# A change to a kernel

A Trainium2 kernel in raw Bass. Each change is traced through the code before it is run; then its result is given, and at the end why.

## The inputs

From the reference program:

~~~python
D_MODEL = 1024
BATCH = 1
SEQ = 256
DEPTH = 2
CHUNK = 64
D_MIX = D_MODEL
POOL_WINDOWS = (2, 4, 8, 16)
N_POOL_GROUPS = len(POOL_WINDOWS)
D_POOL = D_MIX // 4
POOL_GC = D_POOL // N_POOL_GROUPS
D_SGU = D_MIX // 2
SGU_HEADS = 4
SGU_HD = D_SGU // SGU_HEADS
SGU_BLOCK = 128
D_CONV = D_MIX - D_POOL - D_SGU
CONV_W = 3
D_IN = D_POOL + 2 * D_SGU + 3 * D_CONV
SPLITS = (D_POOL, D_POOL + D_SGU, D_POOL + 2 * D_SGU, D_POOL + 2 * D_SGU + D_CONV, D_POOL + 2 * D_SGU + 2 * D_CONV)
D_FF = (7 * D_MODEL) // 2
N_EXPERTS = 8
TOP_K = 2
N_DENSE = (DEPTH + 1) // 2
N_MOE = DEPTH // 2
EPS = 1e-6
Q_BLOCK = 128
D_MIX_2 = D_MODEL
N_HEADS = 8
QK_NOPE = 64
QK_ROPE = 32
QK_DIM = QK_NOPE + QK_ROPE
V_DIM = 64
Q_LORA = 384
KV_LORA = 256
ATTN_W = N_HEADS * V_DIM
CONV_W_2 = D_MIX_2 - ATTN_W
CONV_K = 31
D_FF_2 = 2816
ROPE_THETA = 10000.0
IN_COLS = Q_LORA + KV_LORA + QK_ROPE + 2 * CONV_W_2
_drawn_inputs = setup_inputs
def setup_inputs(seed=0):
    out = dict(first_inputs(seed))
    for name, value in second_inputs(seed + 1).items():
        if name != "x":
            out[name + "_2"] = value
    return out
def setup_inputs(seed=0):
    import zlib
    import numpy as np
    out = dict(_drawn_inputs(seed))
    spreads = {}
    factors = {'sgu_ln_b': 2.846,
     'router_b': 3.614,
     'ffn1_norm_2': 4.349,
     'mix_norm_2': 4.208,
     'q_latent_norm_2': 8.0,
     'kv_latent_norm_2': 8.0,
     'q_norm_2': 8.0,
     'k_norm_2': 8.0,
     'conv_ln_g_2': 4.111,
     'conv_ln_b_2': 4.411,
     'ffn2_norm_2': 5.109}
    for name, (base, spread) in spreads.items():
        noise = np.random.default_rng([zlib.crc32(name.encode()), seed]).standard_normal(out[name].shape)
        drawn = base * np.exp(spread * noise) if base else spread * noise
        out[name] = __import__('jax').numpy.asarray(drawn.astype(out[name].dtype))
    for name, factor in factors.items():
        out[name] = (out[name] * factor).astype(out[name].dtype)
    return out
~~~

## The kernel

This version passes the check below. Parts that the changes do not touch are left out, as marked.

~~~python
from contextlib import ExitStack
import numpy as np
import concourse.bass as bass
from concourse import mybir
F32 = mybir.dt.float32
F32R = mybir.dt.float32r
I32 = mybir.dt.int32
ACT = mybir.ActivationFunctionType
ALU = mybir.AluOpType
AX = mybir.AxisListType.X
P = 128
T = 256
TT = T // P
# ... lines 14 to 28 left out
NH, QK, NOPE, ROPE, VD = 8, 96, 64, 32, 64
QL, KVL = 384, 256
CK = 31
CK_V = 15
CPAD = CK - 1
# ... lines 34 to 51 left out
GATED = (0, 1, 2, 9)
# ... lines 53 to 63 left out
def plan():
    stages = []
    at = dict(B=0, S=0, M=0, W=0, F=0)
# ... lines 67 to 109 left out
def build(nc, A, rope, hide, g_rows, y_rows, out):
    stages = plan()
    with ExitStack() as ctx:
# ... lines 113 to 123 left out
        diag = nc.alloc_sbuf_tensor_at("diag", [P, CK - CK_V, P], F32, offset=nc.sbuf_base)
# ... lines 125 to 134 left out
        ident = sb("ident", [P, P])
        ones = sb("ones", [P, P])
        before = sb("before", [P, P])
        slots = sb("slots", [P, P])
        zeros = sb("zeros", [P, 512], F32R)
        earlier = sb("earlier", [P, NE, NE])
# ... lines 141 to 143 left out
        rbc = sb("rbc", [P, T])
# ... lines 145 to 166 left out
        hvar = sb("hvar", [P, 2, TT, NH])
        hstd = sb("hstd", [P, 2, TT, NH])
# ... lines 169 to 236 left out
        upad = s3("upad", [P, 4, CPAD + T])
        acc = s3("acc", [P, 4, T])
        at_p = base + s3.at
        latsq = nc.alloc_sbuf_tensor_at("latsq", [P, 5, T], F32, offset=at_p)
# ... lines 241 to 256 left out
        banks = ctx.enter_context(nc.psum_tensor("banks", [P, 8, 512], F32))
        bank = [banks[:, i, :] for i in range(8)]
# ... lines 259 to 263 left out
        R_BANK = 5
# ... lines 265 to 285 left out
        main = Ring("")
# ... lines 287 to 305 left out
        chain = sem("chain")
# ... lines 307 to 310 left out
        def ev(name):
            if name not in E:
                E[name] = sem(name)
            return E[name]
# ... lines 315 to 335 left out
        def col(name, i, n=1):
            tile, at = where[name]
# ... lines 338 to 357 left out
        GATE_BANKS = (0, 1, 3, 4)
        KEYS = QK + 2
        Y_BANKS = (4, 0, 1, 5)
        CAT_BANKS, C_BANKS = (4, 0), (6, 1)
# ... lines 362 to 451 left out
        def _(sp):
            for st in stages:
# ... lines 454 to 459 left out
                elif k == "mix2":
                    at = 0
# ... lines 462 to 483 left out
        def act_hi(act, S, c, i, n=PIECE):
# ... lines 485 to 488 left out
        def act_hi_half(act, c, part_no):
            n = PIECE // 2
            if part_no == 0:
                act.wait_ge(main.raw_full[c % RING], 16 * (c // RING + 1))
                act.wait_ge(main.multiplied, split_back(main, c, HRING) + 1)
            ins = nc.scalar.copy(hi[:, hslot(main, c), part_no * n:part_no * n + n],
                                 raw[:, c % RING, part_no * n:part_no * n + n])
            if part_no:
                ins.then_inc(main.hi_done, 1)
# ... lines 498 to 501 left out
        def act_round_h(act, S, t, turned0=0, high=hh):
# ... lines 503 to 521 left out
        def act_ffn(act, st):
            B, n, S0, F0 = st["B"], st["n"], st["S"], st["F"]
            def gate(j, c, i):
                act.wait_ge(main.multiplied, c + 1 + 6 * i)
                act.wait_ge(main.hf_done, S0 + j)
                nc.scalar.copy(part[:, :, :], banks[:, GATE2:GATE2 + 2, T:2 * T]).then_inc(part_done, 1)
                act_hi(act, main, c + 3, i)
                act.wait_ge(gsum_done, F0 + j + 1)
                nc.scalar.activation(sg[:, :, :], gsum[:, :, :], ACT.Silu).then_inc(main.sg_done, 1)
# ... lines 531 to 569 left out
        def act_root(dst, src, n, add=None):
            return nc.scalar.activation(dst, src, ACT.Sqrt, scale=1.0 / n, bias=eps[:, :] if add is None else add)
        def act_norm(act, st):
# ... lines 573 to 595 left out
            if post:
# ... lines 597 to 603 left out
                act_root(std[:, 2:4], ssq[:, 0:2], D).then_inc(ev("post_std"), 1)
                act.wait_ge(ev("post_var"), post["layer"] + 1)
                act.wait_ge(ev("post_ssq"), TT * (post["layer"] + 1))
                for t in range(TT):
                    act_root(std[:, t:t + 1], ssq[:, 2 + t:3 + t], D, rstd[:, 4 + t:5 + t]).then_inc(std_done, 1)
# ... lines 609 to 613 left out
            act_root(std[:, 0:2], ssq[:, 0:2], D).then_inc(std_done, TT)
        def act_last_norm(act):
            nc.scalar.preload_act_table(ACT.Sqrt)
            M = len(real)
            def square(dst, src, at):
                nc.scalar.activation(dst, src, ACT.Square, accum_out=ssq[:, at:at + 1]).then_inc(ssq_done, 1)
# ... lines 620 to 627 left out
            act_root(std[:, 0:1], ssq[:, 0:1], D).then_inc(std_done, 1)
# ... lines 629 to 637 left out
            act_root(std[:, 1:2], ssq[:, 2:3], D, var[:, 0:1]).then_inc(std_done, 1)
# ... lines 639 to 642 left out
        def act_gathered(act, S, e, halves=(0, 1), halves_of_rows=False):
# ... lines 644 to 715 left out
        def act_mix1(act, st):
# ... lines 717 to 731 left out
            def turned_y(dst, chunks, n):
                for i, k in enumerate(chunks):
# ... lines 734 to 738 left out
            act_root(by_group(std)[:, :, ::2], by_group(ssq)[:, :, ::2], DP).then_inc(ev("y_std"), 1)
            act_hi(act, main, B + 7, 0)
            act.wait_ge(ev("v_var"), l + 1)
            act_root(std[:, 2:4], rstd[:, 4:6], 1).then_inc(ev("v_std"), 1)
# ... lines 743 to 752 left out
            act_root(by_group(std)[:, :, 1], by_group(ssq)[:, :, 1], DS).then_inc(ev("y_std"), 1)
            turned_y(lambda k: xh[:, k, :], MIDDLE, 2)
            act_hi(act, main, B + 11, 0)
        def act_mix2(act, st):
            B, l = st["B"], st["layer"]
            nc.scalar.preload_act_table(ACT.Sigmoid)
# ... lines 759 to 763 left out
            def gated(c):
                act.wait_ge(ev("gate_out"), 8 * l + 2 * c + 1)
                nc.scalar.activation(acc[:, c, :], acc[:, c, :], ACT.Sigmoid).then_inc(ev("gate_act"), 1)
                first_tap(c)
            def gated_tanh(c):
                act.wait_ge(ev("gate_out"), 8 * l + 2 * c + 1)
                nc.scalar.activation(acc[:, c, :], acc[:, c, :], ACT.Tanh, scale=0.5).then_inc(ev("gate_act"), 1)
            def first_tap(c):
                act.wait_ge(ev("gate_out"), 8 * l + 2 * c + 2)
                nc.scalar.activation(acc[:, c, :], upad[:, c, 0:T], ACT.Identity, scale=col(("cw2", l), c),
# ... lines 774 to 776 left out
            def latent(c, b, half, gain):
                nc.scalar.activation(latT[:, c, :], bank[b][:, half * T:half * T + T], ACT.Copy,
                                     scale=gain).then_inc(ev("lat_out"), 1)
            def squared(c, b, half):
                nc.scalar.activation(latsq[:, c, :], bank[b][:, half * T:half * T + T],
                                     ACT.Square).then_inc(ev("lat_out"), 1)
# ... lines 783 to 795 left out
            nc.scalar.copy(peT[0:ROPE, :], bank[7][0:ROPE, T:2 * T]).then_inc(ev("lat_out"), 1)
            squared(2, 7, 0)
            nc.scalar.preload_act_table(ACT.Sqrt)
            def head_squares(b, d, g, t, h):
                for i in range(4):
                    ins = nc.scalar.activation(junk[:, 0, 128 * i:128 * i + d], bank[b][:, i * (P if g else QK):
                                               i * (P if g else QK) + d], ACT.Square,
                                               accum_out=sums[:, g, t, 4 * h + i:4 * h + i + 1])
                ins.then_inc(ev("head_sq"), 1)
            for n, (h, t) in enumerate(HALVES):
# ... lines 806 to 812 left out
                if n == 1:
                    act.wait_ge(ev("mix2_var"), 4 * l + 1)
                    act_root(std[:, 2:6], var[:, 2:6], 1).then_inc(ev("mix2_std"), 1)
            act.wait_ge(ev("mix2_var"), 4 * l + 2)
            act_root(hstd[:, 1], hvar[:, 1], QK).then_inc(ev("mix2_std"), 1)
            for n, (h, t) in enumerate(HALVES):
# ... lines 819 to 821 left out
            def q_copy(n):
                h, t = HALVES[n]
                nc.scalar.copy(qk[:, t, 4 * h:4 * h + 4, :], bank[Q_BANKS[t][h]][:, 0:4 * QK].rearrange(
                    "p (h d) -> p h d", h=4)).then_inc(ev("q_out"), 1)
            def q_squares(n):
                h, t = HALVES[n]
                act.wait_ge(ev("head_sq"), 8 * l + 4 + n)
                head_squares(Q_BANKS[t][h], QK, 0, t, h)
# ... lines 830 to 837 left out
            q_squares(2)
            q_squares(3)
            for g in range(4):
# ... lines 841 to 853 stand in the diff
                    act.wait_ge(ev("neg_max"), 8 * l + h + 1)
                    if h >= 2:
                        act.wait_ge(ev("prob_turned"), 8 * l + h - 1)
                    for t in range(TT):
                        c0, c1 = (0, P) if t == 0 else (P, 3 * P)
                        nc.scalar.activation(prob[:, h % 2, c0:c1], bank[h % 2][:, c0:c1], ACT.Exp,
                                             bias=negm[:, 2 * h + t:2 * h + t + 1], scale=prq[:, t, h:h + 1],
                                             accum_out=psum_p[:, t * NH + h:t * NH + h + 1]).then_inc(ev("exp_out"), 1)
                if i >= 1:
                    h = i - 1
                    act.wait_ge(ev("prob_turned"), 8 * l + h + 1)
# ... lines 865 to 882 stand in the diff
            nc.scalar.preload_act_table(ACT.Silu)
            for b in range(2):
                act.wait_ge(ev("cat_turned"), 4 * l + 3 + b)
                for i in range(2):
                    c = 2 * b + i
                    nc.scalar.activation(acc[:, c, :], bank[b][:, i * T:i * T + T], ACT.Silu,
                                         scale=col(("clg", l), c), bias=col(("clb", l), c)).then_inc(achain, 1)
                act.wait_ge(achain, 4 * l + 2 * b + 2)
                nc.scalar.copy(xh[:, 4 + 2 * b:6 + 2 * b, :], acc[:, 2 * b:2 * b + 2, :]).then_inc(ev("cath_out"), 1)
            act_hi(act, main, B + 13, 0)
        @block.scalar
        def _(act):
# ... lines 895 to 897 left out
            nc.scalar.preload_act_table(ACT.Sqrt)
# ... lines 899 to 903 left out
            for st in real:
# ... lines 905 to 915 left out
                elif k == "moe":
# ... lines 917 to 921 left out
                    nc.scalar.preload_act_table(ACT.Exp)
                    act.wait_ge(ev("shifted"), 1)
                    nc.scalar.activation(ex[:], ex[:], ACT.Exp).then_inc(ev("ex_out"), 1)
# ... lines 925 to 937 left out
                if k == "moe":
                    nc.scalar.preload_act_table(ACT.Sqrt)
# ... lines 940 to 943 left out
        def pe_cols(pe, S, c, i, bk, w, by_blocks=None):
# ... lines 945 to 957 left out
        def pe_cols_part(pe, c, bk, parts):
            r, hr = c % RING, hslot(main, c)
            for n in parts:
                s, k = n // KD, n % KD
                o, a = bank[bk][:, s * T:(s + 1) * T], k * FW + s * P
                pe.matmul(o, hi[:, hr, a:a + P], xh[:, k, :], start=(k == 0), stop=False, skip_group_check=True)
                pe.matmul(o, hi[:, hr, a:a + P], xl[:, k, :], start=False, stop=False, skip_group_check=True)
                mm = pe.matmul(o, lo[:, r, a:a + P], xh[:, k, :], start=False, stop=(k == KD - 1),
                               skip_group_check=True)
            return mm
# ... lines 968 to 987 left out
        def pe_toks(pe, S, c, bk, cn, ks=range(KD), x0=0, out0=0, stride=256, first=True, last=True, c0=0, row=None,
                    nt=TT):
            r, hr, row = c % RING, hslot(S, c), row or cn
            for t in range(nt):
                o = bank[bk[t]][:, t * stride:t * stride + cn]
                for n, k in enumerate(ks):
# ... lines 994 to 1024 left out
        def pe_turn_x(pe, M, half):
            if M:
                pe.wait_ge(x_done, 4 * (M - 1) + 2 * half + 2)
            for k in range(4 * half, 4 * half + 4):
                for t in range(TT):
                    mm = pe.transpose(bank[TURN[k // 2]][:, k % 2 * T + t * P:k % 2 * T + t * P + P],
                                      x[:, t, k * P:k * P + P], ident[:, :])
# ... lines 1032 to 1053 left out
        def pe_rows(pe, S, c, i, ah, al, nt, first=False, last=False, between=None):
# ... lines 1055 to 1073 left out
        def pe_wide(pe, S, c, i, bk, free, second=None):
# ... lines 1075 to 1090 left out
        def pe_gate(pe, S, c, i, t, second=None):
# ... lines 1092 to 1100 left out
        def pe_wide_rows(pe, S, c, i, first=False, last=False, high=hh, low=hl, between=None):
# ... lines 1102 to 1165 left out
        def pe_gather(pe, S, e, turn=None, first=False):
# ... lines 1167 to 1200 left out
        def pe_experts(pe, S, st):
# ... lines 1202 to 1234 left out
            def expert(e, last):
# ... lines 1236 to 1240 left out
                if spreads:
# ... lines 1242 to 1245 left out
                    for t in range(TT):
                        mm = pe.transpose(bank[5][:, t * P:t * P + P], pick[:, t, :].bitcast(F32), ident[:, :])
                    mm.then_inc(S.pick_turned, 1)
                def turns():
# ... lines 1250 to 1253 left out
                    for k in range(KD):
                        mm = pe.transpose(bank[4 + k // 4][:, k % 4 * P:k % 4 * P + P], gs[:, k * P:k * P + P], ident[:, :])
# ... lines 1256 to 1299 left out
        def pe_mix1(pe, st):
            B, l = st["B"], st["layer"]
            for m in range(8):
# ... lines 1303 to 1325 left out
                if m == 3:
                    pe.wait_ge(ev("group_in"), 2 * l + 2)
                    for t in range(TT):
                        for c in range(2):
                            mm = pe.transpose(bank[7][:, t * 256 + c * P:t * 256 + c * P + P],
                                              zc[:, c, t * P:t * P + P], ident[:, :])
# ... lines 1332 to 1359 left out
        def pe_mix2(pe, st):
            B, l = st["B"], st["layer"]
            for m in range(3):
                if m == 0:
                    pe_cols_first(pe, st, B, GATE_BANKS[0]).then_inc(main.multiplied, 1)
                    pe_turn_r(pe, st)
                else:
                    pe_cols(pe, main, B + m, 0, GATE_BANKS[m], T,
# ... lines 1368 to 1371 left out
                for s in range(2):
                    mm = pe_whole_cols(pe, B + m, FW, s * P, P, bank[b][:, s * T:s * T + T])
                mm.then_inc(main.multiplied, 1)
# ... lines 1375 to 1380 stand in the diff
            r = (B + 6) % RING
            for n, (h, t) in enumerate(HALVES):
                if n == 3:
                    pe.wait_ge(ev("gate_out"), 8 * l + 6)
                for k in range(2):
# ... lines 1386 to 1399 stand in the diff
                    mm.then_inc(ev("lat_stat"), 1)
            pe_raw_wait(pe, B + 7)
            pe_raw_wait(pe, B + 8)
            pe.wait_ge(ev("lat_out"), 11 * (l + 1))
            for n, (h, t) in enumerate(HALVES):
                if n == 3:
                    pe.wait_ge(ev("small_read"), l + 1)
                for k in range(3):
                    at = (k * NH * QK if k < 2 else 0) + h * 4 * QK
                    mm = pe.matmul(bank[Q_BANKS[t][h]][:, 0:4 * QK], latT[:, k, t * P:t * P + P],
                                   raw[:, (B + (7 if k < 2 else 8)) % RING, at:at + 4 * QK], start=(k == 0), stop=(k == 2))
# ... lines 1411 to 1416 left out
            for g in range(4):
                for h in range(2):
                    for t in range(TT):
                        mm = pe.transpose(bank[g][0:QK, h * T + t * P:h * T + t * P + P], qk[:, t, NH + 2 * g + h, :],
                                          ident[:, :])
# ... lines 1422 to 1428 stand in the diff
                if g >= 2:
                    pe.wait_ge(ev("qkT_out"), 8 * l + g + 1)
                for h in range(2):
                    for t in range(TT):
# ... lines 1433 to 1440 stand in the diff
                    if h % 2 == 0:
                        pe.wait_ge(ev("qkT_out"), 8 * l + 4 + h // 2 + 1)
                    if h >= 2:
                        pe.wait_ge(ev("exp_out"), 16 * l + 2 * (h - 1))
                    b = bank[h % 2]
# ... lines 1446 to 1451 stand in the diff
                    if h >= 2:
                        pe.wait_ge(ev("probT_out"), 8 * l + h - 1)
                    else:
                        pe.wait_ge(ev("qkT_out"), 8 * l + 7 + h)
                    for b in range(3):
                        mm = pe.transpose(bank[2 + h % 2][:, b * P:b * P + P], prob[:, h % 2, b * P:b * P + P],
                                          ident[:, :])
# ... lines 1459 to 1462 left out
                if i >= 2:
                    h = i - 2
                    pe.wait_ge(ev("probT_out"), 8 * l + h + 1)
                    o, at = bank[6 + h // 4], h % 4 * VD
                    pe.matmul(o[:, at:at + VD], probT[:, h % 2, 0:P], v2[:, 0, h, :], start=True, stop=True)
# ... lines 1468 to 1492 stand in the diff
            pe.wait_ge(ev("catl_out"), 4 * l + 1)
            pe_rows(pe, main, B + 10, 0, xh[:, 0:2, :], xl[:, 0:2, :], TT, first=True, between=turn_att)
# ... lines 1495 to 1500 left out
        def pe_router(pe, M):
# ... lines 1502 to 1518 left out
            pe.matmul(bank[7][:, NE:2 * NE], ones[:, :], sel[:, 0, :], start=True, stop=False)
            pe.matmul(bank[7][:, NE:2 * NE], before[:, :], sel[:, 1, :], start=False, stop=True)\
              .then_inc(ev("count_out"), 1)
            pe.matmul(bank[2][:, 0:NE], ones[:, :], sel[:, 0, :], start=True, stop=False)
            pe.matmul(bank[2][:, 0:NE], ones[:, :], sel[:, 1, :], start=False, stop=True)\
# ... lines 1524 to 1558 left out
        def _(pool):
            g = nc.gpsimd
            n = 0
            def link(ins):
                nonlocal n
                n += 1
                ins.then_inc(pchain, 1)
                pool.wait_ge(pchain, n)
            def load_gain(q):
                pool.dma_start(gains[:, :], wide_gains[q].partition_broadcast(P)).then_inc(gain_in, 16)
            link(g.memset(ident[:], 0.0))
            g.affine_select(out=ident[:], in_=ident[:], compare_op=ALU.not_equal, fill=1.0, base=0,
# ... lines 1571 to 1573 left out
            link(g.memset(ones[:], 1.0))
            link(g.memset(poolw[:], 0.0))
            g.affine_select(out=before[:], in_=ones[:], compare_op=ALU.is_gt, fill=0.0, base=0,
# ... lines 1577 to 1579 left out
            g.affine_select(out=earlier[:], in_=ones[:, 0:NE * NE].rearrange("p (e j) -> p e j", e=NE),
# ... lines 1581 to 1631 left out
            for l in range(2):
# ... lines 1633 to 1636 left out
                for k in range(CK_V, CK):
                    g.tensor_scalar(diag[:, k - CK_V, :], ident[:, :], col(("cw2", l), 4 * k + 3), None,
                                    ALU.mult).then_inc(ev("diag_made"), 1)
                pool.wait_ge(main.multiplied, st["B"] + 9)
                pool.dma_start(qkT[QK:KEYS, :, :], hide).then_inc(ev("mask_in"), 16)
        @block.vector
        def _(dve):
            v = nc.vector
            count = [0]
            def note(ins):
                count[0] += 1
                ins.then_inc(chain, 1)
            def settle():
                dve.wait_ge(chain, count[0])
            def link(ins):
                note(ins)
                settle()
# ... lines 1654 to 1700 left out
            def gate_sum(f):
                dve.wait_ge(part_done, 2 * f + 1)
                v.tensor_tensor(gsum[:, :, :], both(GATE2), part[:, :, :], ALU.add).then_inc(gsum_made, 1)
            def ffn(st):
                B, n, S0, F0 = st["B"], st["n"], st["S"], st["F"]
                def gate(j, summed=False):
                    if not summed:
                        gate_sum(F0 + j)
                    dve.wait_ge(gsum_made, F0 + j + 1)
                    v.tensor_tensor(gsum[:, :, :], gsum[:, :, :], rbc_over(2), ALU.mult).then_inc(gsum_done, 1)
# ... lines 1711 to 1713 left out
                def up(j):
                    dve.wait_ge(part_done, 2 * F0 + 2 * j + 2)
                    dve.wait_ge(main.hl_done, S0 + j)
                    v.tensor_tensor(hf[:, :, :], both(UP2), part[:, :, :], ALU.add).then_inc(usum_made, 1)
# ... lines 1718 to 1766 left out
            def join(st, factor, end):
                nxt = after(st)
                for n, (h, t) in enumerate(quarters(st)):
# ... lines 1770 to 1778 left out
                    v.scalar_tensor_tensor(xs, bank[DOWN[2 * t + h]][:, :], factor, xs, ALU.mult,
                                           ALU.add).then_inc(x_done, 1)
# ... lines 1781 to 1790 left out
            def norm(st):
# ... lines 1792 to 1798 left out
                if post:
                    dve.wait_ge(ssq_done, TT * M + TT)
                    v.tensor_scalar(rstd[:, 4:6], ssq[:, 0:2], EPS / D, EPS * EPS, ALU.mult,
                                    ALU.add).then_inc(ev("post_var"), 1)
# ... lines 1803 to 1823 left out
                v.tensor_copy(rbc[:, :], bank[R_BANK][:, 0:T]).then_inc(rbc_done, 1)
# ... lines 1825 to 1847 left out
            def mix1(st):
# ... lines 1849 to 1876 left out
                for k in range(1, CW):
                    for c in range(2):
                        ins = v.scalar_tensor_tensor(zc[:, c, :], zpad[:, c, k:k + T], col(("cw", l), 2 * k + c),
# ... lines 1880 to 1893 left out
                for t in range(TT):
                    ins = v.tensor_tensor(y1[:, t, DP + DS:D], gb[:, t, :], bank[7][:, t * 256:t * 256 + 256], ALU.mult)
# ... lines 1896 to 1933 left out
                for t in range(TT):
                    v.tensor_tensor(vn[:, t, :], vn[:, t, :], lnb[:, :], ALU.add).then_inc(ev("vn_out"), 1)
# ... lines 1936 to 1940 left out
                for t in range(TT):
                    for h in range(SH):
                        ins = v.scalar_tensor_tensor(y1[:, t, DP + h * P:DP + h * P + P], bank[t][:, h * P:h * P + P],
# ... lines 1944 to 2003 left out
            def rows_of():
                at, fits = big[:, :, 0:NE], big[:, :, NE:2 * NE]
# ... lines 2006 to 2014 left out
                settle()
                for k in range(2):
                    for n, of in enumerate((row_sum, gate_of)):
                        note(v.tensor_reduce(of[:, k, :], big2[:, :, (2 * k + n) * NE:(2 * k + n + 1) * NE], AX, ALU.add))
                settle()
                v.tensor_scalar(row_of[:, :, :], row_sum[:, :, :], float(NE * P), None, ALU.add).then_inc(ev("rows_known"), 1)
# ... lines 2021 to 2034 left out
            def experts(S, st, pass_):
# ... lines 2036 to 2049 left out
                def add(e, b):
                    dve.wait_ge(S.spread, 4 * (e if S is again else 0) + b + 1)
                    xs = x[:, b // 2, b % 2 * 512:b % 2 * 512 + 512]
                    v.scalar_tensor_tensor(xs, bank[(4, 5, 6, 4)[b]][:, :], gates[:, b // 2, bass.ds(e, 1)], xs,
                                           ALU.mult, ALU.add).then_inc(S.added, 1)
                def add_rows(k, t):
                    if not (k or t):
                        dve.wait_ge(ev("rows_moved"), 2 * 16 * 2 * TT)
                    elif t == 0:
                        settle()
                    note(v.scalar_tensor_tensor(x[:, t, :], yg[:, k, t, :], gate_of[:, k, t:t + 1], x[:, t, :],
                                                ALU.mult, ALU.add))
                def expert(e, last):
# ... lines 2063 to 2098 left out
                    if last:
                        for b in range(4):
                            add(e, b)
                        return
                    lo_piece(S, B + 3, i1)
                    wide_of(S, st, e + 1)(1, 1, 0, (lambda b: add(e, b)) if spreads else None,
# ... lines 2105 to 2113 left out
            def last_results(done):
                settle()
# ... lines 2116 to 2119 left out
                for b, (h, t) in enumerate(HALVES):
                    dve.wait_ge(main.spread, b + 1)
                    xs = half_of(x, h, t)
                    v.scalar_tensor_tensor(xs, bank[LAST_BANKS[b]][:, :], gates[:, t, NE - 1:NE], xs, ALU.mult,
                                           ALU.add).then_inc(done, 1)
            def mix2(st):
                B, l = st["B"], st["layer"]
                half = ROPE // 2
                note(v.memset(upad[:, :, 0:CPAD], 0.0))
                note(v.tensor_tensor(qkg[:, l, 1, 0:NOPE], qkg[:, l, 1, 0:NOPE], qkg[:, l, 0, 0:NOPE], ALU.mult))
                for g, n in enumerate((QL, KVL)):
                    note(v.scalar_tensor_tensor(r2t[:, g, :], rstd[:, 0:2], 1.0 / n, rstd[:, 0:2], ALU.mult, ALU.mult))
                done, tap_at, ready, end = [1] * 4, [0] * 4, [0, 1, 2], (CK, CK, CK, CK_V)
                def conv(n, chunks):
                    for _ in range(n):
                        left = [c for c in chunks if done[c] < end[c]]
                        if not left:
                            return
                        c = min(left, key=lambda c: tap_at[c])
                        k = done[c]
                        if k == 1:
                            dve.wait_ge(ev("gate_act"), 8 * l + 2 * c + 2)
                        else:
                            dve.wait_ge(chain, tap_at[c])
                        note(v.scalar_tensor_tensor(acc[:, c, :], upad[:, c, k:k + T], col(("cw2", l), 4 * k + c),
                                                    acc[:, c, :], ALU.mult, ALU.add))
                        done[c], tap_at[c] = k + 1, count[0]
                def soft(ins):
                    note(ins)
                    n = count[0]
                    conv(1, ready)
                    dve.wait_ge(chain, n)
                def gate(c):
                    dve.wait_ge(main.multiplied, B + GATED[c] + 1)
                    v.tensor_tensor(acc[:, c, :], bank[GATE_BANKS[c]][:, 0:T], rbc[:, :],
                                    ALU.mult).then_inc(ev("gate_out"), 1)
                def value(c):
                    v.tensor_tensor(upad[:, c, CPAD:], acc[:, c, :], bank[GATE_BANKS[c]][:, T:2 * T],
                                    ALU.mult).then_inc(ev("gate_out"), 1)
                def gated(c):
                    gate(c)
                    conv(2, range(c))
# ... lines 2162 to 2170 stand in the diff
                cos, sin = ropet[:, :, 0:half], ropet[:, :, half:ROPE]
                ga, gb = (qkg[:, l, 0, NOPE + half * i:NOPE + half * i + half].unsqueeze(1).to_broadcast([P, TT, half])
                          for i in range(2))
                for n, (a, b) in enumerate(((cos, ga), (sin, gb), (sin, ga), (cos, gb))):
                    note(v.tensor_tensor(qrope[:, n, :, :], a, b, ALU.mult))
                gated(0)
                conv(9, (0,))
                gated(1)
                conv(9, (0, 1))
                gated(2)
                conv(24, ready)
                lo_piece(main, B + 9, 0)
                conv(16, ready)
# ... lines 2184 to 2189 left out
                for n in range(2):
                    k_out(n)
                    conv(2, ready)
                dve.wait_ge(ev("lat_stat"), l + 1)
                stat = bank[R_BANK][:, T:T + 8].rearrange("p (g t x) -> p g t x", g=2, t=2)[:, :, :, 0]
                vars_ = var[:, 2:6].rearrange("p (g t) -> p g t", g=2)
                v.tensor_tensor(vars_, stat, r2t[:, :, :], ALU.mult).then_inc(ev("mix2_var"), 1)
                for t in range(TT):
                    ins = v.tensor_scalar(kpe[:, t, :], bank[R_BANK][:, T + 32 + t * ROPE:T + 32 + t * ROPE + ROPE],
# ... lines 2199 to 2202 left out
                note(v.tensor_reduce(pes[:, :], kpesq[:], AX, ALU.add))
                note(v.tensor_tensor(kpe[:], kpe[:], qkg[:, l, 1, NOPE:QK].unsqueeze(1).to_broadcast([P, TT, ROPE]),
                                     ALU.mult))
                dve.wait_ge(ev("mix2_std"), 4 * l + 1)
# ... lines 2207 to 2211 left out
                for n, (a, b) in enumerate(((ka, cos), (kb, sin), (ka, sin), (kb, cos))):
# ... lines 2213 to 2215 left out
                settle()
                note(v.tensor_tensor(ka, krt[:, 0], krt[:, 1], ALU.subtract))
                note(v.tensor_tensor(kb, krt[:, 2], krt[:, 3], ALU.add))
                for n in range(2, 4):
                    k_out(n)
                soft(v.tensor_tensor(hvar[:, 1], sums[:, 1], lats2[:, 1, :].unsqueeze(2).to_broadcast([P, TT, NH]),
                                     ALU.mult))
                v.tensor_tensor(hvar[:, 1], hvar[:, 1], pes[:, :].unsqueeze(2).to_broadcast([P, TT, NH]),
                                ALU.add).then_inc(ev("mix2_var"), 1)
                dve.wait_ge(ev("mix2_std"), 4 * l + 2)
                soft(v.reciprocal(hrstd[:, 1].rearrange("p t h -> p (t h)"), hstd[:, 1].rearrange("p t h -> p (t h)")))
                soft(v.tensor_tensor(rks[:], hrstd[:, 1], lats[:, 1, :].unsqueeze(2).to_broadcast([P, TT, NH]),
                                     ALU.mult))
                for t in range(TT):
                    ks = qk[:, t, NH:2 * NH, 0:NOPE]
                    note(v.tensor_tensor(ks, ks, rks[:, t, :].unsqueeze(2).to_broadcast([P, NH, NOPE]), ALU.mult))
                    ins = v.tensor_tensor(qk[:, t, NH:2 * NH, NOPE:QK], kpe[:, t, :].unsqueeze(1).to_broadcast(
# ... lines 2233 to 2235 left out
                settle()
                ins.then_inc(ev("k_ready"), 1)
                for h in range(2):
                    dve.wait_ge(ev("q_out"), 4 * l + 2 * h + 2)
                    hs = slice(4 * h, 4 * h + 4)
                    xa, xb = qk[:, :, hs, NOPE:NOPE + half], qk[:, :, hs, NOPE + half:QK]
                    for n, a in enumerate((xa, xb, xa, xb)):
                        note(v.tensor_tensor(rt[:, n, :, hs, :], a, qrope[:, n, :, :].unsqueeze(2).to_broadcast(
                            [P, TT, 4, half]), ALU.mult))
                    settle()
                    v.tensor_tensor(xa, rt[:, 0, :, hs, :], rt[:, 1, :, hs, :], ALU.subtract)
                    ins = v.tensor_tensor(xb, rt[:, 2, :, hs, :], rt[:, 3, :, hs, :], ALU.add)
                    if h == 0:
                        conv(3, ready)
                ins.then_inc(ev("q_ready"), 1)
                dve.wait_ge(ev("head_sq"), 8 * (l + 1))
                v.tensor_tensor(hvar[:, 0], sums[:, 0], lats2[:, 0, :].unsqueeze(2).to_broadcast([P, TT, NH]),
                                ALU.mult).then_inc(ev("mix2_var"), 1)
                conv(4, ready)
                dve.wait_ge(ev("mix2_std"), 4 * l + 3)
                soft(v.reciprocal(hrstd[:, 0].rearrange("p t h -> p (t h)"), hstd[:, 0].rearrange("p t h -> p (t h)")))
                soft(v.tensor_tensor(hrstd[:, 0], hrstd[:, 0], lats[:, 0, :].unsqueeze(2).to_broadcast([P, TT, NH]),
                                     ALU.mult))
# ... lines 2259 to 2265 stand in the diff
                    note(v.tensor_reduce(nmax[:, 2 * h:2 * h + 1], b[:, 0:P], AX, ALU.max))
                    note(v.tensor_reduce(nmax[:, 2 * h + 1:2 * h + 2], b[:, P:3 * P], AX, ALU.max))
                    settle()
# ... lines 2269 to 2282 stand in the diff
                    link(v.reciprocal(rsum[:, :, hs], psum_p[:, :].rearrange("p (t h) -> p t h", t=TT)[:, :, hs]))
                    v.tensor_tensor(xn[:, :, T * n:T * n + T].rearrange("p t (h d) -> p t h d", h=4),
                                    bank[6 + n][:, :].rearrange("p (t h d) -> p t h d", t=TT, h=4),
# ... lines 2286 to 2288 left out
                    dve.wait_ge(ev("cath_out"), 4 * l + b + 1)
                    v.tensor_tensor(xl[:, to:to + 2, :], src, xh[:, to:to + 2, :].bitcast(F32),
                                    ALU.subtract).then_inc(ev("catl_out"), 1)
# ... lines 2292 to 2302 stand in the diff
                for t in range(TT):
                    note(v.bn_stats(bns[:, t, 0, :], bank[C_BANKS[t]][:, :]))
                settle()
                note(v.bn_aggr(bna[:, 0, :], bns[:, 0, 0, :]))
                v.bn_aggr(bna[:, 1, :], bns[:, 1, 0, :]).then_inc(ev("mix2_var"), 1)
                att_rest(1)
                dve.wait_ge(ev("mix2_std"), 4 * l + 4)
                link(v.reciprocal(rstd[:, 2:4], std[:, 2:4]))
                for t in range(TT):
                    ins = v.tensor_scalar(xn[:, t, 512:1024], bank[C_BANKS[t]][:, :], bna[:, t, 0:1], rstd[:, 2 + t:3 + t],
# ... lines 2313 to 2315 left out
                for b in range(2):
                    cat_rest(2 + b, acc[:, 2 * b:2 * b + 2, :], 4 + 2 * b)
# ... lines 2318 to 2320 left out
            def constants():
# ... lines 2322 to 2330 left out
                for g, w in enumerate(WINDOWS):
                    pr, c = slice(g % 2 * 64, g % 2 * 64 + 64), g // 2
                    note(v.tensor_scalar(invc[pr, c, :], invc[pr, c, :], float(w), None, ALU.min))
                settle()
                link(v.reciprocal(invc[:], invc[:]))
            def later_constants():
                for st in real:
                    if post_before(st):
                        a, b = col(("gain", st["M"]), 0, KD), col(("post", post_before(st)["layer"]), 0, KD)
                        link(v.tensor_tensor(a, a, b, ALU.mult))
                note(v.tensor_tensor(fold[:, :], ident[0:2 * NE, 0:NE], ident[0:2 * NE, NE:2 * NE], ALU.add))
# ... lines 2342 to 2346 left out
            for n, done in enumerate((ev("hi_half"), main.hi_done)):
# ... lines 2348 to 2407 left out
def laid_out(inputs):
# ... lines 2409 to 2415 left out
    mix2 = [m[0:3] + m[4:10] + m[3:4] + [by_rows(a["w_out_2"][l], r, FW) for r in range(0, D, FW)]
            for l, m in enumerate(mix2)]
    a["chan"] = np.zeros((P, 4, P), np.float32)
    for tile, at, _, source, layer, n in chan_rows():
        vectors = a[source] if layer is None else a[source][layer]
        a["chan"][:, tile, at:at + n] = vectors.reshape(n, P).T
# ... lines 2422 to 2428 left out
    for w, pieces in (("gate", gate_pieces), ("up", gate_pieces), ("down", down_pieces)):
# ... lines 2430 to 2452 left out
~~~

## The check

Each version is built for the chip and then run in the instruction-level simulator with its race detector on. The run must end, and the outputs must be finite and agree with the reference within bounds. A version can fail by a data race, a semaphore race, a deadlock, NaN or inf, wrong values, a read of memory that it has not written, or a refusal by the build. The simulator fills memory that was never written with NaN and refuses most reads of bytes that still belong to an earlier tile. The race detector takes semaphore waits and drains, with what follows from them, as order. Queue order serves between TensorE's matmuls and transposes, except in the row-tile case below; on another engine it does not order a compute instruction's write after an earlier compute instruction's read, whatever the distance. It also counts as data races, when nothing orders them, two engines on one PSUM bank and 32-partition quadrant, reads included; two matmuls from different row tiles of one tiling mode into one bank and quadrant; and two Pool instructions in which different Q7 cores both read or both write the same 16 partitions, the cores being counted from each operand's start partition. A wait on an engine's compute instruction covers its earlier compute instructions. Most reads of SBUF or PSUM bytes last written under another tensor's name are refused, padding included.

## Change 1, to the kernel above

~~~diff
--- before.py
+++ after.py
@@ -841,13 +841,14 @@
                 act.wait_ge(ev("qk_turned"), 8 * l + g + 1)
                 nc.scalar.copy(qkT[0:QK, NH + 2 * g:NH + 2 * g + 2, :], bank[g][0:QK, :].rearrange(
                     "p (h t) -> p h t", h=2)).then_inc(ev("qkT_out"), 1)
-            act.wait_ge(ev("mix2_var"), 4 * l + 3)
-            act_root(hstd[:, 0], hvar[:, 0], QK).then_inc(ev("mix2_std"), 1)
-            nc.scalar.preload_act_table(ACT.Exp)
             for g in range(4):
                 act.wait_ge(ev("qk_turned"), 8 * l + 4 + g + 1)
                 nc.scalar.copy(qkT[0:QK, 2 * g:2 * g + 2, :], bank[QT_BANKS[g]][0:QK, :].rearrange(
                     "p (h t) -> p h t", h=2)).then_inc(ev("qkT_out"), 1)
+                if g == 0:
+                    act.wait_ge(ev("mix2_var"), 4 * l + 3)
+                    act_root(hstd[:, 0], hvar[:, 0], QK).then_inc(ev("mix2_std"), 1)
+            nc.scalar.preload_act_table(ACT.Exp)
             for i in range(NH + 1):
                 if i < NH:
                     h = i
@@ -865,18 +866,19 @@
                     if h >= 2:
                         act.wait_ge(ev("att_out"), 8 * l + h - 1)
                     nc.scalar.copy(probT[:, h % 2, :], bank[2 + h % 2][:, 0:3 * P]).then_inc(ev("probT_out"), 1)
-                if i == 0:
+                if i == 1:
                     gated_tanh(3)
-                if i == 1:
+                if i == 2:
                     first_tap(3)
-                if 2 <= i < NH:
-                    act_hi_half(act, B + 9 + i // 2, i % 2)
+                if 3 <= i < NH:
+                    act_hi_half(act, B + 10 + (i - 3) // 2, (i - 3) % 2)
             def cat_high(b):
                 act.wait_ge(ev("cat_turned"), 4 * l + b + 1)
                 nc.scalar.copy(xh[:, 2 * b:2 * b + 2, :], bank[CAT_BANKS[b]][:, :].rearrange(
                     "p (c t) -> p c t", c=2)).then_inc(ev("cath_out"), 1)
             cat_high(0)
             nc.scalar.preload_act_table(ACT.Sqrt)
+            act_hi_half(act, B + 12, 1)
             cat_high(1)
             act.wait_ge(ev("mix2_var"), 4 * l + 4)
             act_root(std[:, 2:4], bna[:, :, 1], 1).then_inc(ev("mix2_std"), 1)
@@ -1375,6 +1377,11 @@
             pe_raw_wait(pe, B + 5)
             pe_whole_cols(pe, B + 5, 160, 0, P, bank[7][:, 0:T])
             pe_whole_cols(pe, B + 5, 160, P, ROPE, bank[7][0:ROPE, T:2 * T]).then_inc(main.multiplied, 1)
+            def statistics(g, u):
+                at, cs = T + 2 * (2 * g + u), ((0, 1, 2), (3, 4))[g]
+                for c in cs:
+                    pe.matmul(bank[R_BANK][:, at:at + 2], latsq[:, c, u * P:u * P + P], ones[:, 0:2],
+                              start=(c == cs[0]), stop=(c == cs[-1]))
             pe_raw_wait(pe, B + 6)
             pe.wait_ge(ev("lat_out"), 11 * l + 2)
             pe.wait_ge(ev("gate_out"), 8 * l + 4)
@@ -1386,14 +1393,14 @@
                     mm = pe.matmul(bank[KV_BANKS[t][h]][:, :], latT[:, 3 + k, t * P:t * P + P],
                                    raw[:, r, k * D + h * 512:k * D + h * 512 + 512], start=(k == 0), stop=(k == 1))
                 mm.then_inc(ev("qkv_mm") if n < 3 else main.multiplied, 1)
+                if n == 0:
+                    pe.wait_ge(ev("lat_out"), 11 * l + 4)
+                    for u in range(TT):
+                        statistics(1, u)
+                    pe.wait_ge(ev("lat_out"), 11 * (l + 1))
+                    statistics(0, 0)
                 if n == 1:
-                    pe.wait_ge(ev("lat_out"), 11 * (l + 1))
-                    for g, cs in enumerate(((0, 1, 2), (3, 4))):
-                        for u in range(TT):
-                            at = T + 2 * (2 * g + u)
-                            for c in cs:
-                                pe.matmul(bank[R_BANK][:, at:at + 2], latsq[:, c, u * P:u * P + P], ones[:, 0:2],
-                                          start=(c == cs[0]), stop=(c == cs[-1]))
+                    statistics(0, 1)
                     for u in range(TT):
                         mm = pe.transpose(bank[R_BANK][:, T + 32 + u * ROPE:T + 32 + u * ROPE + ROPE],
                                           peT[0:ROPE, u * P:u * P + P], ident[0:ROPE, 0:ROPE])
@@ -1422,7 +1429,7 @@
                 mm.then_inc(ev("qk_turned"), 1)
             pe.wait_ge(main.lo_done, split_no(main, B + 9) + 1)
             pe.wait_ge(ev("head_sq"), 8 * l + 5)
-            pe_cols_part(pe, B + 9, GATE_BANKS[3], range(8))
+            pe_cols_part(pe, B + 9, GATE_BANKS[3], range(4))
             pe.wait_ge(ev("q_ready"), l + 1)
             pe.wait_ge(ev("head_sq"), 8 * (l + 1))
             for g in range(4):
@@ -1433,8 +1440,16 @@
                         mm = pe.transpose(bank[QT_BANKS[g]][0:QK, h * T + t * P:h * T + t * P + P], qk[:, t, 2 * g + h, :],
                                           ident[:, :])
                 mm.then_inc(ev("qk_turned"), 1)
-            pe_cols_part(pe, B + 9, GATE_BANKS[3], range(8, 12))
             pe.wait_ge(ev("mask_in"), 16 * (l + 1))
+            def taps(n):
+                if n == 0:
+                    pe.wait_ge(ev("gate_out"), 8 * (l + 1))
+                    pe.wait_ge(ev("diag_made"), (CK - CK_V) * (l + 1))
+                for k in range(CK_V + (0, 3, 6, 9, 12, 14)[n], CK_V + (3, 6, 9, 12, 14, 16)[n]):
+                    mm = pe.matmul(bank[R_BANK][:, 0:T], diag[:, k - CK_V, :], upad[:, 3, k:k + T],
+                                   start=(k == CK_V), stop=(k == CK - 1))
+                if n == 5:
+                    mm.then_inc(ev("conv_mm"), 1)
             for i in range(NH + 2):
                 if i < NH:
                     h = i
@@ -1446,6 +1461,11 @@
                     pe.matmul(b[:, 0:P], qkT[0:KEYS, h, 0:P], qkT[0:KEYS, NH + h, 0:P], start=True, stop=True)
                     pe.matmul(b[:, P:3 * P], qkT[0:KEYS, h, P:T], qkT[0:KEYS, NH + h, :], start=True,
                               stop=True).then_inc(ev("score_out"), 1)
+                if i == 1:
+                    pe_cols_part(pe, B + 9, GATE_BANKS[3], range(4, 8)).then_inc(ev("gate3_mm"), 1)
+                    pe_cols_part(pe, B + 9, GATE_BANKS[3], range(8, 12))
+                if i == NH:
+                    taps(5)
                 if 1 <= i <= NH:
                     h = i - 1
                     pe.wait_ge(ev("exp_out"), 16 * l + 2 * (h + 1))
@@ -1468,25 +1488,17 @@
                     pe.matmul(o[:, T + at:T + at + VD], probT[:, h % 2, P:T], v2[:, 0, h, :], start=True, stop=False)
                     pe.matmul(o[:, T + at:T + at + VD], probT[:, h % 2, T:3 * P], v2[:, 1, h, :], start=False,
                               stop=True).then_inc(ev("att_out"), 1)
-                if i == 0:
+                if i == 2:
                     pe_cols_part(pe, B + 9, GATE_BANKS[3], range(12, 16)).then_inc(main.multiplied, 1)
-                if 2 <= i < NH:
-                    if i == 2:
-                        pe.wait_ge(ev("gate_out"), 8 * (l + 1))
-                        pe.wait_ge(ev("diag_made"), (CK - CK_V) * (l + 1))
-                    for k in range(CK_V + (0, 3, 6, 9, 12, 14)[i - 2], CK_V + (3, 6, 9, 12, 14, 16)[i - 2]):
-                        mm = pe.matmul(bank[R_BANK][:, 0:T], diag[:, k - CK_V, :], upad[:, 3, k:k + T],
-                                       start=(k == CK_V), stop=(k == CK - 1))
-                    if i == NH - 1:
-                        mm.then_inc(ev("conv_mm"), 1)
-            pe.wait_ge(ev("conv31_out"), l + 1)
-            for t in range(TT):
-                for c in range(4):
-                    mm = pe.transpose(bank[C_BANKS[t]][:, c * P:c * P + P], acc[:, c, t * P:t * P + P], ident[:, :])
-            mm.then_inc(ev("c_turned"), 1)
+                if 3 <= i < NH:
+                    taps(i - 3)
             def turn_att():
                 pe.wait_ge(ev("att_ready"), 2 * l + 2)
                 pe_turn(pe, xn, (None, 0), range(2, 4), ev("cat_turned"))
+                for t in range(TT):
+                    for c in range(4):
+                        mm = pe.transpose(bank[C_BANKS[t]][:, c * P:c * P + P], acc[:, c, t * P:t * P + P], ident[:, :])
+                mm.then_inc(ev("c_turned"), 1)
             def turn_c():
                 pe.wait_ge(ev("c_ready"), l + 1)
                 pe_turn(pe, xn, (None, None, 0, 1), range(4, 8), ev("cat_turned"))
@@ -2162,9 +2174,17 @@
                     dve.wait_ge(ev("gate_act"), 8 * l + 2 * c + 1)
                     link(v.tensor_tensor(acc[:, c, :], acc[:, c, :], rbc[:, :], ALU.mult))
                     value(c)
+                def gate_turned(c):
+                    dve.wait_ge(ev("gate3_mm"), l + 1)
+                    v.tensor_tensor(acc[:, c, :], bank[GATE_BANKS[c]][:, 0:T], rbc[:, :],
+                                    ALU.mult).then_inc(ev("gate_out"), 1)
                 def gated_tanh(c):
                     dve.wait_ge(ev("gate_act"), 8 * l + 2 * c + 1)
-                    link(v.scalar_tensor_tensor(acc[:, c, :], acc[:, c, :], 1.0, rbc[:, :], ALU.add, ALU.mult))
+                    note(v.scalar_tensor_tensor(acc[:, c, :], acc[:, c, :], 1.0, rbc[:, :], ALU.add, ALU.mult))
+                    n = count[0]
+                    conv(2, ready)
+                    dve.wait_ge(chain, n)
+                    dve.wait_ge(main.multiplied, B + GATED[c] + 1)
                     v.scalar_tensor_tensor(upad[:, c, CPAD:], acc[:, c, :], 0.5, bank[GATE_BANKS[c]][:, T:2 * T],
                                            ALU.mult, ALU.mult).then_inc(ev("gate_out"), 1)
                 lo_piece(main, B + 2, 0)
@@ -2259,7 +2279,6 @@
                 note(v.tensor_scalar(prq[:], hrstd[:, 0], SCALE, None, ALU.mult))
                 note(v.tensor_scalar(mrq[:], hrstd[:, 0], -SCALE, None, ALU.mult))
                 settle()
-                conv(6, ready)
                 for h in range(NH):
                     dve.wait_ge(ev("score_out"), 8 * l + h + 1)
                     b = bank[h % 2]
@@ -2269,14 +2288,14 @@
                     v.tensor_tensor(negm[:, 2 * h:2 * h + 2], nmax[:, 2 * h:2 * h + 2], mrq[:, :, h],
                                     ALU.mult).then_inc(ev("neg_max"), 1)
                     if h == 1:
+                        gate_turned(3)
+                    if h == 2:
                         gated_tanh(3)
-                    if h == 2:
+                    if h == 3:
                         ready.append(3)
-                    conv((2, 1, 1, 4, 2, 4, 4, 4)[h], ready)
-                    if h == 4:
+                    conv((0, 4, 0, 4, 4, 1, 4, 4)[h], ready)
+                    if h == 5:
                         lo_piece(main, B + 10, 0)
-                    if h == 0:
-                        gate(3)
                 def att_half(n):
                     hs = slice(4 * n, 4 * n + 4)
                     dve.wait_ge(ev("att_out"), 8 * l + 4 * n + 4)
@@ -2292,11 +2311,12 @@
                 def att_rest(b):
                     cat_rest(b, bank[CAT_BANKS[b]][:, :].rearrange("p (c t) -> p c t", c=2), 2 * b)
                 att_half(0)
-                conv(200, ready)
                 dve.wait_ge(ev("conv_mm"), l + 1)
                 settle()
-                v.tensor_tensor(acc[:, 3, :], acc[:, 3, :], bank[R_BANK][:, 0:T], ALU.add).then_inc(ev("conv31_out"), 1)
+                link(v.tensor_tensor(acc[:, 3, :], acc[:, 3, :], bank[R_BANK][:, 0:T], ALU.add))
                 att_rest(0)
+                conv(200, ready)
+                settle()
                 att_half(1)
                 lo_piece(main, B + 11, 0)
                 dve.wait_ge(ev("c_turned"), l + 1)
~~~

### Trace

1. Inventory, in diff order.
   - Act, second qkT loop: `act_root(hstd[:, 0], ...)` moves to after g == 0, and the Exp table load goes after the loop (mix2_var, mix2_std, qkT_out).
   - Act, head loop: `gated_tanh(3)` moves to i == 1 and `first_tap(3)` to i == 2. `act_hi_half` covers i = 3..7, plus one call after `cat_high(0)`.
   - PE: new helper `statistics(g, u)` on R_BANK = 5, columns T + 2(2g+u).
   - PE: the statistics are spread over n == 0 and n == 1, with lat_out waits 11l+4 and 11(l+1).
   - PE: parts of chunk B+9 into GATE_BANKS[3] = bank 4 are now 0..3 early; 4..7 with new semaphore gate3_mm and then 8..11 at i == 1; 12..15 at i == 2.
   - PE: `taps(n)` runs at i = 3..7 and NH. The conv31_out wait goes, and the acc transposes to banks 6 and 1 move into `turn_att`.
   - DVE: `gate_turned` at h == 1 waits on gate3_mm. `gated_tanh` at h == 2 holds conv(2) and a wait on multiplied. The conv counts change, and the `conv(200, ready)` drain moves past `att_rest(0)`.

2. Act, sqrt move. Does it stall? g == 0 waits qk_turned 8l+5, which PE posts after q_ready and head_sq 8(l+1). DVE posts q_ready and then the third mix2_var without a visible wait on qkT_out. Beyond that, the copies for g = 1..3 need only qk_turned. The copy under the Sqrt table is a filler function, present in every set. The Exp load still precedes the first Exp. No cycle.

3. Act, high halves. Trips: i = 3 is (B+10, 0), i = 4 (B+10, 1), i = 5 (B+11, 0), i = 6 (B+11, 1), i = 7 (B+12, 0), then the added call (B+12, 1). The old loop gave the same six calls for i = 2..7, so hi_done counts are unchanged. Part 0 waits on multiplied for an older chunk. HRING is in a left-out line, but even if that chunk were B+9, PE posts it at i = 2 needing only probT_out 8l+1, which Act gives at its i = 1. That closes.

4. Statistics. Each (g, u) sequence starts at cs[0] and stops at cs[-1] before the next begins in bank 5, so a later `start` clears no open sum. The columns are 256, 258 for g = 0 and 260, 262 for g = 1, as before. The kv matmuls between fill whole banks `KV_BANKS[t][h]`, a left-out list. lat_out 11l+4 is taken to cover latsq chunks 3 and 4; the calls that order it are left out. The full wait precedes g = 0, whose last square, `squared(2, 7, 0)`, is printed. lat_stat still follows all of them on PE.

5. Parts of B+9. `pe_cols_part` uses s = n // KD with KD = 8 (8 chunks of 128 make D = 1024), and its output is `bank[bk][:, s * T:(s + 1) * T]`. Parts 0..7 fill bank 4 columns 0:256, and parts 8..15 fill columns 256:512. So after part 7 the gate half is complete, and gate3_mm is posted on that last matmul. Part 8 has start = True, which clears bits and not data; the gate sum is finished, so its value survives.

6. Who reads bank 4 meanwhile? `gate_turned(3)` is `dve.wait_ge(ev("gate3_mm"), l + 1)` and then a `tensor_tensor` with input `bank[GATE_BANKS[c]][:, 0:T]`, which is bank 4, all 128 partitions. The old `gate(3)` waited on `main.multiplied` at B + GATED[3] + 1 = B+10, posted after part 15, so PE had finished with the bank. What holds PE back now? The very next statement after gate3_mm is `pe_cols_part(pe, B + 9, GATE_BANKS[3], range(8, 12))`. It writes bank 4 columns 256:512 on the same four quadrants, and `pe_cols_part` has no wait inside.

7. Could another chain order the two? Take l = 0. At i = 1 PE posts score_out 2, then gate3_mm 1, then parts 8..11 (12 matmuls). DVE at h == 1 waits score_out 2, reduces, posts neg_max 2, waits gate3_mm 1 and reads bank 4. The read lacks any wait on a PE increment after part 7, so it may begin while parts 8..11 run. In the other direction, parts 8..11 wait for nothing from DVE. Part 12 at i = 2 comes after exp_out 4, which needs neg_max 2, but `gate_turned` is issued after neg_max 2 and its own gate_out 7 is awaited by PE only through gate_out 8 at taps(0). Thus parts 12..15 are unordered with the read as well. Queue order binds PE to itself only.

8. Do different columns rescue it? The Trainium skill's PSUM page says that a TensorE write and a VectorE read on one bank and quadrant collide even at disjoint columns, and that the guard must be by bank and quadrant. The stated race detector counts the same pair. The pair is therefore a bank conflict. Each layer has it.

9. `gated_tanh` at h == 2: it waits gate_act 8l+7, which Act gives at i = 1 after gate_out 8l+7. It then waits multiplied B+10, which PE posts at i = 2 after att_out 1. PE needs exp_out 4 and probT_out 1 there, both from Act i <= 1. The upad read side is thus sound, and no ring of waits forms. Act `first_tap(3)` at i == 2 waits gate_out 8, posted after that; exp of head 2 came earlier on Act with neg_max 3.

10. Taps: slices (0,3), (3,6), (6,9), (9,12), (12,14), (14,16) cover 16 taps. n = 0..4 run at i = 3..7 and n = 5 at i = 8, which posts conv_mm. Bank 5 is otherwise read by DVE only after conv_mm. That part is ordered.

11. acc transposes without conv31_out: DVE runs conv(200), `settle()` and `att_half(1)`. PE waits att_ready 2l+2 in `turn_att` before reading acc. The increment line is left out, but by its count of two per layer it belongs to `att_half(1)`, and a wait covers earlier DVE instructions. acc[:, 3] is linked after the bank 5 add, so further taps follow it in order. DVE then waits c_turned, which needs catl_out 1 from `att_rest(0)`, already issued. No deadlock appears.

12. Weighing. Values and counts hold in every place traced; the arithmetic would come out right if the bank were free. The one fault is the bank 4 overlap: `gate_turned(3)` reading columns 0:256 against parts 8..15 writing columns 256:512, with no wait between them on any schedule. The forecast is that the race detector reports this PSUM bank conflict in the first mix2 layer.

Verdict before the run: it fails with a data race (chance of passing: 5 in 100).

### Result

The version failed with a data race.

~~~text
PsumBankConflict: PSUM bank conflict (core 0): DVE READ(banks) and the earlier PE WRITE(banks) both use PSUM bank 4, partitions 0-31, and nothing orders them: the earlier instruction is PE instruction #7837 and engine DVE is only synchronized with PE instructions through #7825.
Prior Instruction I-7968 :  PE Matmult out=[dt.float32@banks_set+2304:[[4096, 128], [1, 256]]] in=[dt.float32r@xhl_set+1536:[[4096, 128], [1, 256]], dt.float32r@lo_49_set+896:[[12288, 128], [1, 128]]] start_tensor_calc=False stop_tensor_calc=False tile_size=(128, 128) tile_position=(0, 0) 
Current Instruction I-12386 : DVE TensorTensor wait:S[gate3_mm]>=1 out=[dt.float32@acc_85_set+768:[[1024, 128], [1, 256]]] in=[dt.float32@banks_set+2048:[[4096, 128], [1, 256]], dt.float32@rbc_set:[[256, 128], [1, 256]]] op=AluOpType.mult  update:S[gate_out]++1
~~~

## Trying a fix

Steps 6 and 7 found this. The DVE TensorTensor waiting gate3_mm >= 1 is `gate_turned(3)`; PE instruction #7837 belongs to `range(8, 12)`, beyond #7825. PE must wait for gate_out 8l+7, the increment on that read, before writing bank 4 again.

~~~diff
--- before.py
+++ after.py
@@ -1464,4 +1464,5 @@
                 if i == 1:
                     pe_cols_part(pe, B + 9, GATE_BANKS[3], range(4, 8)).then_inc(ev("gate3_mm"), 1)
+                    pe.wait_ge(ev("gate_out"), 8 * l + 7)
                     pe_cols_part(pe, B + 9, GATE_BANKS[3], range(8, 12))
                 if i == NH:
~~~

The wait puts parts 8..15 after the read, and DVE already waits for part 7. DVE reaches that read with score_out 8l+2, which PE posts earlier in the same trip, so no cycle forms. Each layer adds eight gate_out increments and `gate_turned(3)` makes the seventh, so the count fits. The main risk is a hidden second fault, such as the moved acc transposes into banks 6 and 1 around the left-out `pe_rows` body. Chance of passing: 77 in 100.

The patched version passed the check.

The pass confirms the added order and the count `8 * l + 7`; the patched version was not run on a chip. The patch cures the fault and keeps `gate3_mm` and the early gate. It gives up the overlap of parts 8 to 11 with the read, and PE's later work in that trip, such as the `prob` transposes, also stands behind the wait. The second fault feared around the left-out `pe_rows` body did not show.

## Why change 1 failed

The deciding rule is in the check text and on the Trainium skill's PSUM page: two engines collide by bank and 32-partition quadrant, disjoint columns included. The old `gate(3)` waited on `main.multiplied`, posted after part 15.

A chip can be harmed too: the page gives `PSUM_COLLISION`, status 1004 and mostly wrong read data when such accesses overlap. This kernel was not run on one.

The trace in hindsight. Steps 6 to 8 decided it, and they hold except in one detail. Step 7 is too narrow where it says that PE awaits `gate_out` 7 only through `gate_out` 8 at `taps(0)`: Act waits for `gate_out` 7 in `gated_tanh(3)` before it posts `exp_out` 6, which PE awaits earlier at `i == 3`. That is still after parts 8 to 15, so the conclusion stands.

Step 10 is false in "Bank 5 is otherwise read by DVE only after conv_mm": DVE reads `bank[R_BANK][:, T:T + 8]` after `lat_stat`, then the `kpe` source in the same bank. Both precede `gate_out` 8 on DVE, which `taps(0)` awaits, so the order holds.

Step 3 is too narrow where it says that PE's post at `i == 2` needs only `probT_out` 8l+1: in that trip PE also awaits `exp_out` up to 16l+4 and `qkT_out` up to 8l+8. Act posts both without waiting for that post, so no cycle forms.

Steps 3, 4 and 11 rested partly on left-out lines: HRING, the `lat_out` calls and the `att_ready` increment. The patched version keeps all three arrangements and passes, which settles them for the check only. The runs showed no second fault.

To carry over. When a new, earlier semaphore lets VectorE read one half of a PSUM bank, check whether TensorE's next matmuls still write the other half. The guard must cover the whole bank and quadrant, not just the columns read.
